# A change to a kernel

A Trainium2 kernel in raw Bass. Each change is traced through the code before it is run; then its result is given, and at the end why.

## The inputs

From the reference program:

~~~python
D_MODEL = 1024
BATCH = 1
SEQ = 128
DEPTH = 2
DEC_BATCH = 1
DEC_SEQ = 1024
PAST_LEN = 128
GRID_W = 64
N_EVEN = (DEPTH + 1) // 2
N_ODD = DEPTH // 2
EPS = 1e-6
W_A = D_MODEL
H_A = 8
BW_A = W_A // H_A
CONV_W = 4
LRU_C = 8.0
W_B = D_MODEL
G_B = 8
GW_B = W_B // G_B
IN_E = 2 * W_A + 2 * W_B
OUT_E = W_A + W_B
H_C = 8
DK_C = D_MODEL // H_C
DV_C = 2 * D_MODEL // H_C
QK_C = H_C * DK_C
W_C = H_C * DV_C
IN_O = 2 * QK_C + 3 * W_C + 4 * H_C
CHUNK = 128
kernel_name = 'hybrid_rglru_fourier_mlstm_step'
_drawn_inputs = setup_inputs
def setup_inputs(seed: int = 0) -> dict:
    key = jax.random.key(seed)
    ks = jax.random.split(key, 32)
    f32 = jnp.float32
    def nrm(k, shape, s):
        return jax.random.normal(k, shape, f32) * s
    u = jax.random.uniform(ks[0], (N_EVEN, 2, W_A), f32, 0.9, 0.999)
    a = u ** (1.0 / LRU_C)
    lru_lambda = jnp.log(a) - jnp.log1p(-a)
    b_if = jnp.concatenate([nrm(ks[1], (N_ODD, 2, 1, H_C), 0.1),
                            3.0 + 3.0 * jax.random.uniform(ks[2], (N_ODD, 2, 1, H_C), f32)], axis=2)
    return {
        'x_prompt': nrm(ks[3], (BATCH, SEQ, D_MODEL), 1.0),
        'x_sample': nrm(ks[4], (DEC_BATCH, DEC_SEQ, D_MODEL), 1.0),
        'c': nrm(ks[5], (DEC_BATCH, D_MODEL), 1.0),
        'state_lru': nrm(ks[6], (DEC_BATCH, N_EVEN, 2, W_A), 0.5),
        'state_mlstm_C': nrm(ks[7], (DEC_BATCH, N_ODD, 2, H_C, DK_C, DV_C), 0.05),
        'state_mlstm_n': nrm(ks[8], (DEC_BATCH, N_ODD, 2, H_C, DK_C), 0.5),
        'state_mlstm_m': jax.random.uniform(ks[9], (DEC_BATCH, N_ODD, 2, H_C), f32, 0.0, 2.0),
        'c_ctx': nrm(ks[10], (D_MODEL,), 1.0),
        'w_mod': nrm(ks[11], (DEPTH, D_MODEL, 3 * D_MODEL), 0.5 * D_MODEL ** -0.5),
        'b_mod': nrm(ks[12], (DEPTH, 3 * D_MODEL), 0.02),
        'g_pre': 1.0 + nrm(ks[13], (DEPTH, D_MODEL), 0.02),
        'g_post': 1.0 + nrm(ks[14], (DEPTH, D_MODEL), 0.02),
        'w_in_e': nrm(ks[15], (N_EVEN, D_MODEL, IN_E), D_MODEL ** -0.5),
        'conv_w': nrm(ks[16], (N_EVEN, CONV_W, W_A), CONV_W ** -0.5),
        'conv_b': nrm(ks[17], (N_EVEN, W_A), 0.02),
        'w_rg': nrm(ks[18], (N_EVEN, 2, H_A, BW_A, BW_A), BW_A ** -0.5),
        'b_rg': nrm(ks[19], (N_EVEN, 2, W_A), 0.02),
        'w_ig': nrm(ks[20], (N_EVEN, 2, H_A, BW_A, BW_A), BW_A ** -0.5),
        'b_ig': nrm(ks[21], (N_EVEN, 2, W_A), 0.02),
        'lru_lambda': lru_lambda,
        'w_four': nrm(ks[22], (N_EVEN, G_B, GW_B, GW_B), GW_B ** -0.5),
        'b_four': nrm(ks[23], (N_EVEN, W_B), 0.02),
        'w_out_e': nrm(ks[24], (N_EVEN, OUT_E, D_MODEL), OUT_E ** -0.5),
        'w_in_o': nrm(ks[25], (N_ODD, D_MODEL, IN_O), D_MODEL ** -0.5),
        'b_if': b_if,
        'w_out_o': nrm(ks[26], (N_ODD, W_C, D_MODEL), W_C ** -0.5),
    }
def setup_inputs(seed=0):
    import zlib
    import numpy as np
    out = dict(_drawn_inputs(seed))
    spreads = {}
    factors = {'state_mlstm_C': 8.0,
     'state_mlstm_n': 2.807,
     'state_mlstm_m': 4.761,
     'b_rg': 8.0,
     'b_ig': 6.779,
     'b_four': 6.792}
    for name, (base, spread) in spreads.items():
        noise = np.random.default_rng([zlib.crc32(name.encode()), seed]).standard_normal(out[name].shape)
        drawn = base * np.exp(spread * noise) if base else spread * noise
        out[name] = __import__('jax').numpy.asarray(drawn.astype(out[name].dtype))
    for name, factor in factors.items():
        out[name] = (out[name] * factor).astype(out[name].dtype)
    return out
~~~

## The kernel

This version passes the check below. Parts that the changes do not touch are left out, as marked.

~~~python
import numpy as np
import concourse.bass as bass
from concourse import mybir
F32, F32R = mybir.dt.float32, mybir.dt.float32r
ALU = mybir.AluOpType
ACT = mybir.ActivationFunctionType
ds = bass.ds
P = 128
D = 1024
KC = D // P
NCTX, NLAT = 128, 1024
T = NCTX + NLAT
NT = T // P
NJ, JW = 3, T // 3
H = 8
# ... lines 16 to 19 left out
LAT = NCTX + GAP
# ... lines 21 to 23 left out
    def __init__(self, eng, sem, base=0):
        self.eng, self.sem, self.base, self.n = eng, sem, base, 0
    def link(self, ins):
        ins.then_inc(self.sem, 1)
        self.n += 1
        self.eng.wait_ge(self.sem, self.base + self.n)
def build(nc, a, out):
    sem = nc.alloc_semaphore
    bottom = [(nc.sbuf_base + 31) // 32 * 32]
    def sb(name, shape, dt=F32, at=None):
        at = bottom if at is None else at
        t = nc.alloc_sbuf_tensor_at(name, list(shape), dt, offset=at[0])
        at[0] += (int(np.prod(shape[1:])) * 4 + 31) // 32 * 32
        assert at[0] <= nc.sbuf_usable_end, (name, at[0])
        return t
    h_at = bottom[0]
# ... lines 40 to 59 left out
    zone = bottom[0]
# ... lines 61 to 63 left out
    PS = nc.alloc_psum_tensor("psum_groups", [P, 2, 3, 512], F32)
    PX = nc.alloc_psum_tensor("psum_extra", [P, 2, 512], F32)
    y_dram = nc.dram_tensor("y_scratch", (16, P, T), F32).ap()
    x_dram = nc.dram_tensor("x_scratch", (T, D), F32).ap()
# ... lines 68 to 70 left out
    def w_load(sp, pair, slot, src):
        if not isinstance(pair, int) or pair >= 1:
            sp.wait_ge(w_lo, pair * 2 + slot - 1)
        sp.dma_start(WRAW[:, slot, :].rearrange("p (k n) -> p k n", k=src.shape[1]), src).then_inc(w_loaded[slot], 16)
# ... lines 75 to 82 left out
    def in_tile(w, col):
        return w.rearrange("(k p) n -> p k n", p=P)[:, :, ds(col, P)]
    def project(pe, pair, slot, group, hi, lo, k0=0, start=True, stop=True, ready=None, middle=None):
# ... lines 86 to 99 left out
    def project_group(pe, pair, slot, bank, g, hi, lo, k0=0, start=True, stop=True, ready=None, middle=None):
# ... lines 101 to 117 left out
    rows_in = [sem(f"x_rows_then_w_out_loaded_{k}") for k in range(KC)]
    normed, modulated, h_hi, h_lo = sem("x_normed"), sem("h_modulated"), sem("h_hi_ready"), sem("h_lo_ready")
    def modulate(eng, out, x, l, k, c):
        return eng.activation(out, x, ACT.Identity, scale=AM[:, l, k, c:c + 1], bias=SH[:, l, k, c:c + 1])
    mod_rest_ready, four_y_out, fourier_y_ready = sem("mod_rest_ready"), sem("fourier_y_stored"), sem("fourier_y_ready")
    mlstm_y_out, mlstm_evacuated, mlstm_turned_out = sem("y_stored"), sem("projection_evacuated"), sem("y_ready")
    mlstm_state_out = sem("context_state_stored")
    def setup_over(eng):
        eng.wait_ge(h_lo, KC)
    y_in = [[sem(f"{what}_loaded_{c}") for c in range(4)] for what in ("w_mod_then_y_tile_0", "y_tile_1")]
    Y_BASE = ((32, 16, 16, 16), (0, 0, 0, 0))
    yo_hi, yo_lo, y_used = sem("y_tile_hi_ready"), sem("y_tile_lo_ready"), sem("y_tile_used")
    wo_hi, wo_lo, first_lo = sem("w_out_hi_ready"), sem("w_out_lo_ready"), sem("first_operands_lo_ready")
# ... lines 131 to 135 left out
    diag_ready, x_turned = sem("x_rstd_diagonal_ready"), sem("x_turned_to_channels")
# ... lines 137 to 144 stand in the diff
    Y0LO = sb("y_tile_lo_0", [P, 2 * KC, P], F32R, at=stage_at)
    Y1HI = sb("y_tile_hi_1", [P, 2 * KC, P], F32R, at=stage_at)
    Y1RAW = sb("y_tile_raw_1", [P, 2 * KC, P], at=list(stage_at))
# ... lines 148 to 152 left out
    XR = sb("x_rows_residual", [P, 2, D], at=z)
    GAIN = sb("gain_rows_latent", [P, D], at=z)
    GAINC = [sb(f"gain_rows_context_{l}", [P, D], at=[(zone, h_at)[l] + 65536]) for l in range(2)]
# ... lines 156 to 203 stand in the diff
    def setup():
        XR = sb("x_rows", [P, NT, D], at=[h_at])
# ... lines 206 to 218 left out
        x_in = rows_in + [sem("x_loaded_8")]
# ... lines 220 to 229 left out
        def on_sync(sp):
# ... lines 231 to 332 left out
        def on_vector(dve):
# ... lines 334 to 362 left out
            for k in range(KC):
# ... lines 364 to 371 left out
                dve.tensor_tensor(HLO[:, k, :], TMP[:, k % 2, :], HHI[:, k, :].bitcast(F32), ALU.subtract).then_inc(h_lo, 1)
        return {"sync": on_sync, "gpsimd": on_gpsimd, "tensor": on_tensor, "scalar": on_scalar, "vector": on_vector}
# ... lines 374 to 386 stand in the diff
    mix_zone = [zone + scan_bytes]
# ... lines 388 to 409 left out
    S = sb("butterfly", [P, 2, 4, 2, P], at=mix_zone)
    M = sb("butterfly_mid", [P, 4, 2, P], at=mix_zone)
# ... lines 412 to 417 left out
    def lru():
# ... lines 419 to 426 left out
        A = sb("decay", [P, 2, TP], at=z)
# ... lines 428 to 434 left out
        y_ready, y_out = lru_y_ready, lru_y_out
        lam_steps, prm_ready = sem("lambda_abs_then_exp"), sem("lru_params_ready")
        scanned, summed, summed_ctx = sem("states_ready"), sem("states_added"), sem("context_y_ready")
# ... lines 438 to 685 left out
    def fourier():
# ... lines 687 to 692 left out
        y_out = four_y_out
        ua_out, ub_out, zb_out = (sem(s) for s in ("ua_ready", "ub_ready", "zb_ready"))
        y_ready = fourier_y_ready
# ... lines 696 to 698 left out
        def on_sync(sp):
            def w_mod_columns(q):
                if q:
                    sp.wait_ge(mod_part, q)
                src = a["w_mod"][0][:, 2 * D:3 * D] if q == 0 else a["w_mod"][1][:, (q - 1) * D:q * D]
# ... lines 704 to 718 left out
            for c in range(2):
                for n in range(2):
                    y_load(sp, 0, n, c)
            sp.wait_ge(y_out, 16 * 4)
            for n in range(2):
# ... lines 724 to 735 stand in the diff
                pool.dma_start(y_dram[ds(i + KC, 1)].rearrange("a p t -> p (a t)"), YT[:]).then_inc(y_out, 16)
            with pool.Fori(0, KC // 2 - 1) as m:
                for slot in range(2):
                    pool.wait_ge(cw_done, m * 2 + 1 + slot)
# ... lines 740 to 750 stand in the diff
            pe.wait_ge(table_in, 48)
# ... lines 752 to 849 left out
        def on_vector(dve):
# ... lines 851 to 887 left out
            def outputs(i, first):
                dve.wait_ge(f_done, i + 1)
                if first:
                    dve.wait_ge(lru_y_out, KC * 16)
                else:
                    dve.wait_ge(y_out, i * 16)
                b4 = B4[:, ds(i, 1)]
                by_k1 = "p (k2 k1) -> p k1 k2"
                dve.scalar_tensor_tensor(YT[:, 0:NCTX], PS[:, 1, 2, 0:P], b4, GZ[:, 0:NCTX], ALU.add, ALU.mult)
                ch.link(dve.scalar_tensor_tensor(
                    YT[:, NCTX:T].rearrange(by_k1, k1=8), PS[:, 1, 0:2, :].rearrange("p b (k n) -> p (b k) n", n=P), b4,
                    GZ[:, NCTX:T].rearrange(by_k1, k1=8), ALU.add, ALU.mult))
                dve.sem_inc(y_ready, 1)
# ... lines 901 to 913 left out
            for q in range(4):
                bias = BM[:, 0, 16:24] if q == 0 else BM[:, 1, 8 * q - 8:8 * q]
                src = PX[:, q // 2, q % 2 * 256:q % 2 * 256 + 256].rearrange("p (b j r) -> p j b r", b=2, j=4)[:, :, :, 0:2]
# ... lines 917 to 922 left out
            for l, at in ((0, 0), (1, 24)):
                ins = dve.tensor_tensor(GP[:, l], MD[:, at:at + 8, :], GN[:, 1, l, :].unsqueeze(2).to_broadcast([P, 8, 2]),
# ... lines 925 to 930 stand in the diff
        SEQ = 4 * KC
        def bank(n):
            return PS[:, 0, n % 3, :]
# ... lines 934 to 939 left out
        def out_half(t):
# ... lines 941 to 946 stand in the diff
                    sp.wait_ge(x_out, 16 * (NT * l + t - 1))
                    if l == 0:
                        sp.wait_ge(x_turned, t - 1)
                if l:
                    src = x_dram[t * P:(t + 1) * P, :]
                else:
                    src = a["x_prompt"][0] if t == 0 else a["x_sample"][0, (t - 1) * P:t * P, :]
                sp.dma_start(XR[:, t % 2, :], src).then_inc(mod_then_residual_in[t % 2], 16)
            def store_x(t):
                sp.wait_ge(x_pool, NT * l + t + 1)
                sp.wait_ge(x_ready, NT * l + t + 1)
                if l:
                    dst = out["y_prompt"][0] if t == 0 else out["y_sample"][0, (t - 1) * P:t * P, :]
                else:
                    dst = x_dram[t * P:(t + 1) * P, :]
# ... lines 962 to 968 stand in the diff
                    elif n + 2 == NS - 1:
                        sp.wait_ge(x_pool, NT * l + 2 * c + 1)
                        y_load(sp, l, n + 2, c)
# ... lines 972 to 984 left out
            if next_tiles:
                w_load(sp, *at_seq(SEQ + 2), next_tiles[2])
                w_load(sp, *at_seq(SEQ + 3), next_tiles[3])
# ... lines 988 to 1014 stand in the diff
                for c, dst in ((1, PX[:]), (0, PS[:, 1, 0:2, :])):
                    for k in range(KC):
                        ins = pe.matmul(dst[:, k // 4, k % 4 * P:(k % 4 + 1) * P],
                                        GP[:, l, k, c:c + 1].to_broadcast([P, P]), IDENT[:],
                                        start=True, stop=True, skip_group_check=True)
                    ins.then_inc(gain_rows, 1)
            def turn(t):
                pe.wait_ge(diag_ready, t + 1)
                for k in range(KC):
# ... lines 1024 to 1040 stand in the diff
                elif n >= NT + 3:
                    pe.wait_ge(scaled, 2 * (NT * l + t - 2))
# ... lines 1043 to 1053 stand in the diff
                def q_part(g):
                    return project_group(pe, *at_seq(SEQ + 1), PS[:, 0, g, 0:JW], g, h2hi, h2lo)
# ... lines 1056 to 1067 left out
        def on_scalar(act):
# ... lines 1069 to 1074 left out
            def second_half(t):
                used(act, l, NT + t, 3)
                act.wait_ge(*((x_ready, NT * l + t) if t else (half_out, NT * (l + 1))))
                act.activation(OUTB[:], bank(NT + t), ACT.Square, accum_out=SSB[:, t:t + 1]).then_inc(square_sum, 1)
# ... lines 1079 to 1081 left out
                act.activation(YSTD[:, t:t + 1], SSB[:, t:t + 1], ACT.Sqrt, scale=1.0 / D, bias=SSA[:, t:t + 1]).then_inc(y_std, 1)
            def square_x(t):
# ... lines 1084 to 1089 left out
                act.wait_ge(x_sum, t + 1)
                act.activation(XSTD[:, t:t + 1], SSX[:, t:t + 1], ACT.Sqrt, scale=1.0 / D, bias=EPSB[:]).then_inc(x_std, 1)
# ... lines 1092 to 1106 stand in the diff
            wo_split_hi(act, l, 1, 0)
            for c in range(4):
                y_split_hi(act, l, 3, c)
            for n in range(3, NS + 1):
                t = n - NT
                if t <= 0:
                    first_half(n - 1)
                    if n == 3:
# ... lines 1115 to 1118 left out
                        act.activation(GAIN[:].rearrange("p (b n) -> p b n", b=2), PS[:, 1, 0:2, :], ACT.Copy).then_inc(gain_ready, 1)
# ... lines 1120 to 1139 left out
        def on_vector(dve):
# ... lines 1141 to 1169 left out
                                      op).then_inc(h_arg, 1)
# ... lines 1171 to 1185 stand in the diff
            for n in range(3, NS + 1):
                t = n - NT
                if t <= 0:
                    for c in ((n - 2,) if n < 7 else (5, 6) if n == 7 else (7,) if n == 8 else ()):
                        wo_split_lo(dve, l, 1, c)
                    if t == 0:
                        dve.wait_ge(half_out, NT * (l + 1))
                        dve.tensor_scalar(SSA[:], SSA[:], 1.0 / D, EPS, ALU.mult, ALU.add).then_inc(mean_ready, 1)
# ... lines 1194 to 1208 left out
                if l == 0 and t >= 1:
# ... lines 1210 to 1216 stand in the diff
    QCOL, KCOL, VCOL, OCOL, ZCOL = 0, D, 2 * D, 4 * D, 6 * D
    SEQ0 = 33
    ROWS_N = 40
    rows_dram = nc.dram_tensor("gate_rows", (2, 2, H, T), F32).ap()
# ... lines 1221 to 1226 stand in the diff
        V0 = sb("v_rows_0", [P, NT, DV1], at=z)
# ... lines 1228 to 1231 left out
        GP_ROWS = sb("gate_products", [P, T], at=list(z))
# ... lines 1233 to 1243 left out
        BI, BF, M0 = (sb("row_" + n, [ROWS_N, 1], at=z) for n in ("b_i", "b_f", "m0"))
        MP, ME, DR, NM = (sb("chunk_" + n, [ROWS_N, NT], at=z) for n in ("m_before", "m_end", "decay", "m_new"))
# ... lines 1246 to 1255 left out
        IG, FG, E, S, S2, RST, M = (sb("rows_" + n, [ROWS_N, T], at=rows_z) for n in (
            "i", "f", "e", "s", "s2", "reset", "m"))
        WI, WK, B, DEL, A = IG, FG, E, S, RST
        parts = ((0, 0), (1, 32))
        small_in, rows_sb = sem("gate_small_loaded"), sem("gates_in_sbuf")
        cleared, moved, f_ready, exp_ready, args_ready, exps_ready, neg_ready = (sem(s) for s in (
            "rows_cleared", "rows_moved", "f_rows_ready", "exp_f_ready", "exponents_ready", "exponentials_ready",
            "max_rows_ready"))
# ... lines 1264 to 1268 left out
        KS_BANK = [BANK[2], BANK[3], BANK[4], BANK[0], BANK[1], BANK[2]]
        ROUNDS = [(0, 4), (4, 8), (8, 9)]
        mask_in, ones_ready = sem("causal_loaded"), sem("v_ones_ready")
        rows_in, carry_in, c_in = sem("max_rows_loaded"), sem("carry_rows_loaded"), sem("state_loaded")
        va_done, evacuated = sem("v_first_product"), mlstm_evacuated
        ks_done, ks_out = sem("k_and_scores_done"), sem("k_and_scores_evacuated")
        turned, post_out = sem("h_turned"), mlstm_turned_out
        y_out = mlstm_y_out
# ... lines 1277 to 1280 left out
        g_ready = sem("gate_ready")
        chain = sem("mlstm_dve_chain")
        def pair(j, n):
            if isinstance(j, int):
                return at_seq(SEQ0 + n if j == 0 else SEQ0 + 8 * j - 4 + n - (4 if j == H else 0))
            return j * 4 + (SEQ0 - 4 + n) // 2, (SEQ0 - 4 + n) % 2
        def jobs(j):
            return range(4) if isinstance(j, int) and j == 0 else range(4, 8) if isinstance(j, int) and j == H else range(8)
# ... lines 1289 to 1292 left out
        def tile_source(j, n):
            last = jobs(j)[-1]
            if n > last:
                return tile_source(j + 1, n - last - 1 + (4 if isinstance(j, int) and j == H - 1 else 0))
            if n in (2, 3):
                return v_tile(j, n - 2)
            if n < 2:
                return in_tile(w_o, j * P + (QCOL, KCOL)[n])
            return in_tile(w_o, j * DV + ((OCOL, ZCOL)[n % 2] + (n - 4) // 2 * P - DV))
        def run(eng, body, chained=None):
# ... lines 1303 to 1316 left out
        def on_sync(sp):
# ... lines 1318 to 1335 stand in the diff
                    for d in range(2):
# ... lines 1337 to 1340 left out
            def store_y(h):
                sp.wait_ge(post_out, h * 5 + 5)
                sp.dma_start(y_dram[ds(h * 2, 2)].rearrange("b p t -> p b t"),
                             G[:].rearrange("p (b t) -> p b t", b=2)).then_inc(y_out, 16)
            def load_weights_of(j, p, after=None, count=0):
                if after:
                    sp.wait_ge(after, count)
                sp.dma_start(DM[p][:], rows_dram[0, :, ds(j, 1)].rearrange("d h t -> (d h) t").partition_broadcast(P)
                             ).then_inc(rows_in, 16)
            def body(j, p, qkv, ml, post):
# ... lines 1351 to 1359 left out
                if ml:
                    sp.dma_start(QW[:], rows_dram[1, :, ds(h, 1)].rearrange("d h t -> (d h) t").partition_broadcast(P)
                                 ).then_inc(carry_in, 16)
                    with nc.allow_non_contiguous_dma("normalisers, one element per partition"):
                        for d in range(2):
                            sp.dma_start(C[:, d, 0:DV], a["state_mlstm_C"][0, 0, d, ds(h, 1)].rearrange("h k v -> k (h v)")
                                         ).then_inc(c_in, 16)
                            sp.dma_start(C[:, d, DV:DV1], a["state_mlstm_n"][0, 0, d, ds(h, 1)].rearrange("h k -> k h")
# ... lines 1368 to 1374 stand in the diff
                        store_y(h - 1)
                    if ml and n == max(first, 5):
# ... lines 1377 to 1394 stand in the diff
            for d, r in parts:
                pool.dma_start(rows_dram[0, d], M[r:r + H, :]).then_inc(m_stored, 16)
            with nc.allow_non_contiguous_dma("one element per partition"):
                for d, r in parts:
                    pool.dma_start(out["new_m"][0, 0, d].rearrange("(h o) -> h o", o=1), NM[r:r + H, 0:1]).then_inc(m_out, 16)
            pool.wait_ge(exps_ready, 4)
            for d, r in parts:
                pool.dma_start(rows_dram[1, d], WI[r:r + H, :]).then_inc(stored, 16)
                pool.dma_start(dec_dram[d], DR[r:r + H, :]).then_inc(stored, 16)
# ... lines 1404 to 1408 left out
        def on_tensor(pe):
# ... lines 1410 to 1472 left out
            def values(j, first, last, done, middle=None):
                for k in range(KC):
# ... lines 1475 to 1481 left out
                    for t in range(first, last):
                        n = t - first
                        dst = PS[:, 0, n // 2, n % 2 * DV:(n % 2 + 1) * DV]
# ... lines 1485 to 1492 left out
            def body(j, p, qkv, ml, post):
                h, q = j - 1, 1 - p
                def job(n, middle=None):
                    if n not in jobs(j) or isinstance(j, int) and j == 0 and n == 0:
                        return
                    if not isinstance(j, int) or j or n:
                        pe.wait_ge(evacuated, before(j, n))
                    if n == 2:
                        values(j, 0, 6, va_done, middle)
                    elif n == 3:
                        values(j, 6, 9, None)
                    else:
                        project(pe, *pair(j, n), 0, h2hi, h2lo, middle=middle)
                def steps(*some):
                    if ml:
                        for s in some:
                            step(h, q, s, post)
                def turn_before():
                    if post:
# ... lines 1512 to 1521 stand in the diff
                    job(2, turn_before)
                    steps(0)
                    job(3)
# ... lines 1525 to 1533 left out
                else:
                    job(4, turn_before)
                    steps(0)
                    job(5, lambda: steps(1))
                    steps(2)
# ... lines 1539 to 1545 stand in the diff
            group = PS[:, 0, :, 0:JW]
            rows = PS[:, 0].rearrange("p b (t n) -> p (b t) n", n=DV)
            def weights(j, p):
                act.wait_ge(d_args, j + 1)
                act.activation(DM[p][:], DM[p][:], ACT.Exp).then_inc(d_exp, 1)
            def body(j, p, qkv, ml, post):
# ... lines 1552 to 1563 stand in the diff
                    else:
                        projected(act, *pair(j, n))
# ... lines 1566 to 1573 left out
                    elif n in (4, 6):
                        if post or n == 6:
                            act.wait_ge(g_ready, j * 2 + ((n - 4) // 2 - 2))
                        ins = act.activation(by_bank(TO[:]), group, ACT.Tanh, scale=0.5)
                    else:
                        b = (n - 5) // 2
                        if b == 0 and post:
                            act.wait_ge(y_out, j * 16 - 16)
# ... lines 1582 to 1586 left out
                    if n == 0 and not ml:
                        act.wait_ge(f_ready, 1)
                        act.activation(E[:], FG[:], ACT.Abs).then_inc(f_abs, 1)
# ... lines 1590 to 1598 stand in the diff
            run(act, body)
        def on_vector(dve):
# ... lines 1601 to 1603 left out
            def forget_gates(between):
                dve.wait_ge(moved, 64)
                dve.wait_ge(small_in, 16 * 7)
                dve.tensor_scalar(FG[:], FG[:], BF[:, 0:1], None, ALU.add).then_inc(f_ready, 1)
                ch.link(dve.tensor_scalar(IG[:], IG[:], BI[:, 0:1], None, ALU.add))
                dve.wait_ge(f_ready, 1)
                dve.wait_ge(exp_ready, 1)
                log1p(dve, ch, E[:], S[:], S2[:], between)
                ch.link(dve.scalar_tensor_tensor(S[:], FG[:], 0.0, S[:], ALU.min, ALU.subtract))
                dve.tensor_tensor_scan(B[0:H, :], RST[0:H, :], S[0:H, :], 0.0, op0=ALU.mult, op1=ALU.add)
# ... lines 1614 to 1619 stand in the diff
                for t0, t1 in ((0, NCTX), (NCTX, T)):
                    for d, r in parts:
                        w = slice(t0, t1) if d == 0 else slice(t1 - 1, None if t0 == 0 else t0 - 1, -1)
                        first = 0.0 if t0 == 0 else M0[r:r + H, 0:1]
                        ins = dve.tensor_tensor_scan(M[r:r + H, w], DEL[r:r + H, w], A[r:r + H, w], first,
                                                     op0=ALU.add, op1=ALU.max)
                ch.link(ins)
                ch.link(dve.tensor_tensor(S2[:], B[:], M[:], ALU.add))
                dve.tensor_copy(MP[0:H, 1:2], M0[0:H, :])
                dve.tensor_copy(MP[32:40, 8:9], M0[32:40, :])
                dve.tensor_copy(MP[0:H, 2:9], S2[0:H, 255:T - 1:P])
                dve.tensor_copy(MP[32:40, 1:8], S2[32:40, 256::P])
                dve.tensor_copy(ME[0:H, :], M[0:H, P - 1::P])
                dve.tensor_copy(ME[32:40, :], M[32:40, 0::P])
                dve.tensor_copy(NM[0:H, 0:1], S2[0:H, P - 1:P])
                ch.link(dve.tensor_copy(NM[32:40, 0:1], S2[32:40, 0:1]))
                rows3 = "r (c n) -> r c n"
                spread = [ROWS_N, NT, P]
                dve.tensor_tensor(WI[:].rearrange(rows3, n=P), MP[:].unsqueeze(2).to_broadcast(spread),
                                  M[:].rearrange(rows3, n=P), ALU.subtract)
                dve.tensor_tensor(WK[:].rearrange(rows3, n=P), A[:].rearrange(rows3, n=P),
                                  ME[:].unsqueeze(2).to_broadcast(spread), ALU.subtract)
                ch.link(dve.tensor_tensor(DR[:], MP[:], ME[:], ALU.subtract))
                dve.sem_inc(args_ready, 1)
                ch.link(dve.tensor_scalar(M[:], M[:], -1.0, None, ALU.mult))
                dve.sem_inc(neg_ready, 1)
# ... lines 1646 to 1725 left out
            def gate(j, b):
# ... lines 1727 to 1729 left out
                dve.scalar_tensor_tensor(g, TO[:], 1.0, g, ALU.add, ALU.mult).then_inc(g_ready, 1)
            def body(j, p, qkv, ml, post):
                h, q = j - 1, 1 - p
                def split(n):
                    w_split_lo(dve, *pair(j, n))
                def steps(*some):
# ... lines 1736 to 1746 stand in the diff
                    weigh_k(h)
                    split(2)
# ... lines 1749 to 1766 left out
                else:
                    split(5)
                    weigh_k(h)
                    weigh_scores(h, q)
# ... lines 1771 to 1783 stand in the diff
                    self.before = ch.n
# ... lines 1785 to 1789 left out
                    ch.base, ch.n = 0, self.before + 2 * LINKS * (H // 2 - 2)
# ... lines 1791 to 1807 stand in the diff
            for phase in phases:
                phase["sync"](sp)
        @block.gpsimd
        def _(pool):
# ... lines 1812 to 1814 left out
        def _(pe):
# ... lines 1816 to 1818 left out
        def _(act):
# ... lines 1820 to 1822 left out
        def _(dve):
            for phase in phases:
                phase["vector"](dve)
def consts():
    b, k1, k2 = np.arange(P)[:, None, None], np.arange(8)[None, :, None], np.arange(P)[None, None, :]
# ... lines 1828 to 1854 left out
~~~

## The check

Each version is built for the chip and then run in the instruction-level simulator with its race detector on. The run must end, and the outputs must be finite and agree with the reference within bounds. A version can fail by a data race, a semaphore race, a deadlock, NaN or inf, wrong values, a read of memory that it has not written, or a refusal by the build. The simulator fills memory that was never written with NaN and refuses most reads of bytes that still belong to an earlier tile. The race detector takes semaphore waits and drains, with what follows from them, as order. Queue order serves between TensorE's matmuls and transposes, except in the row-tile case below; on another engine it does not order a compute instruction's write after an earlier compute instruction's read, whatever the distance. It also counts as data races, when nothing orders them, two engines on one PSUM bank and 32-partition quadrant, reads included; two matmuls from different row tiles of one tiling mode into one bank and quadrant; and two Pool instructions in which different Q7 cores both read or both write the same 16 partitions, the cores being counted from each operand's start partition. A wait on an engine's compute instruction covers its earlier compute instructions. Most reads of SBUF or PSUM bytes last written under another tensor's name are refused, padding included.

## Change 1, to the kernel above

~~~diff
--- before.py
+++ after.py
@@ -137,8 +137,18 @@
     h_arg, h2_hi, h2_lo = sem("h_in_psum"), sem("h2_hi_ready"), sem("h2_lo_ready")
     DH = D // 2
     NS = 2 * NT
-    WO = [sb(f"w_out_half_{b}", [P, KC, 2, 2 * DH], F32R, at=[(zone, h_at)[b]]) for b in range(2)]
-    WORAW = [sb(f"w_out_raw_{b}", [P, KC, 2, 2 * DH], at=[(zone, h_at)[b]]) for b in range(2)]
+    EARLY = 2
+    def wo_place(l, b, c):
+        if l and c < EARLY:
+            b = 1 - b
+        return (zone, h_at)[b] + c * 8 * D
+    WO = [[[sb(f"w_out_{l}_{b}_{c}", [P, 2, 2 * DH], F32R, at=[wo_place(l, b, c)]) for c in range(KC)]
+           for b in range(2)] for l in range(2)]
+    WORAW = [[[sb(f"w_out_raw_{l}_{b}_{c}", [P, 2 * DH], at=[wo_place(l, b, c) + 4 * D]) for c in range(KC)]
+              for b in range(2)] for l in range(2)]
+    first_at = [h_at + EARLY * 8 * D]
+    YF = sb("y_first", [P, 2, 2, 4, P], F32R, at=list(first_at))
+    YFRAW = sb("y_first_raw", [P, 2, 2, 4, P], at=first_at)
     Y0HI = [sb(f"y_tile_hi_0_{l}", [P, 2 * KC, P], F32R, at=[(h_at, zone)[l] + 65536]) for l in range(2)]
     stage_at = [h_at + 73728]
     Y0RAW = sb("y_tile_raw_0", [P, 2 * KC, P], at=list(stage_at))
@@ -156,48 +166,57 @@
     OUTB = sb("out_second_half", [P, DH], at=z)
     DIAG = sb("x_rstd_diagonal", [P, P], at=z)
     SSA, SSB, SSX, YSTD, XSTD = (sb("rows_" + n, [P, NT], at=z) for n in ("ssa", "ssb", "ssx", "ystd", "xstd"))
+    FIRST = [(0, 0), (1, 0), (0, 1), (1, 1), (2, 0), (2, 1), (0, 2), (1, 2), (2, 2), (0, 3), (1, 3), (2, 3)]
     def y_order(n, c):
-        return 2 * c + n if n < 2 else 4 * n + c
+        return FIRST.index((n, c)) if n < 3 else 4 * n + c
     def used(eng, l, n, c):
         eng.wait_ge(y_used, 4 * NS * l + y_order(n, c) + 1)
     def y_hi_at(l, n, c):
+        if l and n < 2 and c == 0:
+            return YF[:, n, 0]
         if n == NS - 1:
             return Y2[:, c, 0]
         return (Y1HI if n % 2 else Y0HI[l])[:, 4 * c:4 * c + 4, :]
     def y_lo_at(l, n, c):
+        if l and n < 2 and c == 0:
+            return YF[:, n, 1]
         if n == NS - 1:
             return Y2[:, c, 1]
         return (Y1LO if n % 2 else Y0LO)[:, 4 * c:4 * c + 4, :]
-    def y_raw_at(n, c):
+    def y_raw_at(l, n, c):
+        if l and n < 2 and c == 0:
+            return YFRAW[:, n, 1]
         if n == NS - 1:
             return Y2RAW[:, c, 1]
         return (Y1RAW if n % 2 else Y0RAW)[:, 4 * c:4 * c + 4, :]
     def y_load(sp, l, n, c):
         src = y_dram[4 * c:4 * c + 4].rearrange("k p t -> p k t")[:, :, n % NT * P:(n % NT + 1) * P]
-        sp.dma_start(y_raw_at(n, c), src).then_inc(y_in[n % 2][c], 16)
+        sp.dma_start(y_raw_at(l, n, c), src).then_inc(y_in[n % 2][c], 16)
     def y_split_hi(act, l, n, c):
         act.wait_ge(y_in[n % 2][c], Y_BASE[n % 2][c] + 16 * (NT * l + n // 2 + 1))
-        act.activation(y_hi_at(l, n, c), y_raw_at(n, c), ACT.Copy).then_inc(yo_hi, 1)
+        act.activation(y_hi_at(l, n, c), y_raw_at(l, n, c), ACT.Copy).then_inc(yo_hi, 1)
     def y_split_lo(eng, l, n, c):
         eng.wait_ge(yo_hi, 4 * NS * l + y_order(n, c) + 1)
-        first = n < 2 and c == 0
-        eng.tensor_tensor(y_lo_at(l, n, c), y_raw_at(n, c), y_hi_at(l, n, c).bitcast(F32), ALU.subtract
-                          ).then_inc(first_lo if first else yo_lo, 1)
+        eng.tensor_tensor(y_lo_at(l, n, c), y_raw_at(l, n, c), y_hi_at(l, n, c).bitcast(F32), ALU.subtract
+                          ).then_inc(yo_lo, 1)
     def y_split(eng, l, n, c):
-        eng.wait_ge(yo_lo, (4 * NS - 2) * l + y_order(n, c) - 1)
+        eng.wait_ge(yo_lo, 4 * NS * l + y_order(n, c) + 1)
     def wo_load(sp, l, b, c):
         src = (a["w_out_e"], a["w_out_o"])[l][0].rearrange("(k p) n -> p k n", p=P)[:, 2 * c:2 * c + 2, b * DH:(b + 1) * DH]
-        sp.dma_start(WORAW[b][:, c, 1].rearrange("p (k n) -> p k n", k=2), src).then_inc(rows_in[c], 16)
+        sp.dma_start(WORAW[l][b][c][:].rearrange("p (k n) -> p k n", k=2), src).then_inc(rows_in[c], 16)
     def wo_split_hi(act, l, b, c):
         act.wait_ge(rows_in[c], 16 * (2 * l + b + 2))
-        act.activation(WO[b][:, c, 0], WORAW[b][:, c, 1], ACT.Copy).then_inc(wo_hi, 1)
+        act.activation(WO[l][b][c][:, 0], WORAW[l][b][c][:], ACT.Copy).then_inc(wo_hi, 1)
     def wo_split_lo(eng, l, b, c):
         eng.wait_ge(wo_hi, KC * (2 * l + b) + c + 1)
-        first = b == 0 and c < 4
-        eng.tensor_tensor(WO[b][:, c, 1], WORAW[b][:, c, 1], WO[b][:, c, 0].bitcast(F32), ALU.subtract
+        first = l == 0 and b == 0 and c < 4
+        eng.tensor_tensor(WO[l][b][c][:, 1], WORAW[l][b][c][:], WO[l][b][c][:, 0].bitcast(F32), ALU.subtract
                           ).then_inc(first_lo if first else wo_lo, 1)
     def wo_split(eng, l, b, c):
-        eng.wait_ge(wo_lo, (2 * KC - 4) * l + KC * b + c - 3)
+        if l == 0 and b == 0 and c < 4:
+            eng.wait_ge(first_lo, c + 1)
+        else:
+            eng.wait_ge(wo_lo, 2 * KC * l + KC * b + c - 3)
     def outputs_over(eng):
         eng.wait_ge(x_out, 16 * NT)
         eng.wait_ge(h2_lo, NT)
@@ -374,13 +393,15 @@
     def log1p(dve, ch, E, S, S2, between=None):
         ch.link(dve.tensor_scalar(S, E, 2.0, None, ALU.add))
         ch.link(dve.reciprocal(S, S))
+        if between:
+            between("inverted")
         ch.link(dve.tensor_tensor(S, S, E, ALU.mult))
         ch.link(dve.tensor_tensor(S2, S, S, ALU.mult))
         ch.link(dve.tensor_scalar(E, S2, 1.0 / 17, None, ALU.mult))
         for m in range(7, 0, -1):
             ch.link(dve.scalar_tensor_tensor(E, E, 1.0 / (2 * m + 1), S2, ALU.add, ALU.mult))
-            if between:
-                between(m)
+        if between:
+            between("summed")
         ch.link(dve.scalar_tensor_tensor(E, E, 1.0, S, ALU.add, ALU.mult))
         ch.link(dve.tensor_scalar(S, E, 2.0, None, ALU.mult))
     scan_bytes = 4 * ((4 * 2 * TP + 31) // 32 * 32)
@@ -724,12 +745,17 @@
                 y_load(sp, 0, n, 2)
             sp.wait_ge(y_ready, KC)
             wo_load(sp, 0, 0, 4)
+            for c in range(2):
+                used(sp, 0, 0, c)
+                y_load(sp, 0, 2, c)
             sp.wait_ge(y_out, 16 * KC)
             wo_load(sp, 0, 0, 5)
             for n in range(2):
                 y_load(sp, 0, n, 3)
             for c in range(6, KC):
                 wo_load(sp, 0, 0, c)
+            used(sp, 0, 0, 2)
+            y_load(sp, 0, 2, 2)
         def on_gpsimd(pool):
             def store_y(i):
                 pool.wait_ge(y_ready, i + 1)
@@ -740,11 +766,9 @@
                     pool.dma_start(WF[:, slot, :], a["w_four"][0][ds(m * 2 + 2 + slot, 1)].rearrange("a p n -> p (a n)")
                                    ).then_inc(wf_in[slot], 16)
                     store_y(m * 2 + slot)
-            store_y(KC - 2)
             for c in range(4):
                 wo_split_lo(pool, 0, 0, c)
-            for n in range(2):
-                y_split_lo(pool, 0, n, 0)
+            store_y(KC - 2)
             store_y(KC - 1)
             pool.wait_ge(y_out, 16 * KC)
         def on_tensor(pe):
@@ -925,6 +949,8 @@
                                         ALU.mult)
             ch.link(ins)
             dve.sem_inc(mod_rest_ready, 1)
+            for n in range(2):
+                y_split_lo(dve, 0, n, 0)
             outputs(KC - 1, False)
         return {"sync": on_sync, "gpsimd": on_gpsimd, "tensor": on_tensor, "scalar": on_scalar, "vector": on_vector}
     def outputs(l, next_tiles):
@@ -941,6 +967,27 @@
             return OUTA[:, t + 1, :]
         def gain(t):
             return GAINC[l] if t == 0 else GAIN
+        def products(pe, n, k):
+            b, c = n // NT, k // 4
+            if k % 4 == 0:
+                y_split(pe, l, n, c)
+            y_hi, y_lo = y_hi_at(l, n, c)[:, k % 4, :], y_lo_at(l, n, c)[:, k % 4, :]
+            w = [WO[l][b][k // 2][:, part, k % 2 * DH:(k % 2 + 1) * DH] for part in range(2)]
+            for m, (y, part) in enumerate(((y_hi, 0), (y_lo, 0), (y_hi, 1))):
+                ins = pe.matmul(bank(n), y, w[part], start=k == 0 and m == 0, stop=k == 2 * KC - 1 and m == 2)
+            if k % 4 == 3:
+                ins.then_inc(y_used, 1)
+        def first_products(pe, k0, k1):
+            if l and k0 == 0:
+                pe.wait_ge(mlstm_evacuated, 8 * H)
+            for k in range(k0, k1):
+                if k % 2 == 0:
+                    wo_split(pe, l, 0, k // 2)
+                for n in range(2):
+                    products(pe, n, k)
+        def alone(pe, k0, k1):
+            for k in range(k0, k1):
+                products(pe, 2, k)
         def on_sync(sp):
             def load_residual(t):
                 if t >= 2:
@@ -962,7 +1009,7 @@
                 sp.dma_start(dst, XR[:, t % 2, :]).then_inc(x_out, 16)
             for n in range(NS):
                 t = n - NT
-                for c in range(4):
+                for c in range(3 if n == 0 else 0, 4):
                     if n + 2 < NS - 1:
                         used(sp, l, n, c)
                         y_load(sp, l, n + 2, c)
@@ -988,27 +1035,11 @@
             else:
                 sp.wait_ge(x_out, 16 * NT * (l + 1))
         def on_gpsimd(pool):
-            if l:
-                wo_split_lo(pool, l, 0, 0)
-                for n in range(2):
-                    y_split_lo(pool, l, n, 0)
-                for c in range(1, 4):
-                    wo_split_lo(pool, l, 0, c)
             for t in range(NT):
                 pool.wait_ge(mod_then_residual_in[t % 2], 16 * (2 + (NT + 1 - t % 2) // 2 * l + t // 2))
                 pool.wait_ge(scaled, 2 * (NT * l + t) + 1)
                 pool.tensor_tensor(XR[:, t % 2, 0:DH], out_half(t), XR[:, t % 2, 0:DH], ALU.add).then_inc(x_pool, 1)
         def on_tensor(pe):
-            def products(n, k):
-                b, c = n // NT, k // 4
-                if k % 4 == 0 and (n >= 2 or c):
-                    y_split(pe, l, n, c)
-                y_hi, y_lo = y_hi_at(l, n, c)[:, k % 4, :], y_lo_at(l, n, c)[:, k % 4, :]
-                w = [WO[b][:, k // 2, part, k % 2 * DH:(k % 2 + 1) * DH] for part in range(2)]
-                for m, (y, part) in enumerate(((y_hi, 0), (y_lo, 0), (y_hi, 1))):
-                    ins = pe.matmul(bank(n), y, w[part], start=k == 0 and m == 0, stop=k == 2 * KC - 1 and m == 2)
-                if k % 4 == 3:
-                    ins.then_inc(y_used, 1)
             def spread_gain():
                 pe.wait_ge(mod_rest_ready, 1)
                 pe.wait_ge(*((mlstm_turned_out, 5 * H) if l else (fourier_y_ready, KC)))
@@ -1024,17 +1055,13 @@
                     ins = pe.matmul(h_view(t)[:, k, :], XR[:, t % 2, k * P:(k + 1) * P], DIAG[:],
                                     start=True, stop=True, skip_group_check=True)
                 ins.then_inc(x_turned, 1)
-            if l:
-                pe.wait_ge(mlstm_evacuated, 8 * H)
-            pe.wait_ge(first_lo, 10 if l else 6)
-            for k in range(2 * KC):
-                if k == 4 and l:
-                    pe.wait_ge(first_lo, 12)
-                if k >= KC and k % 2 == 0:
-                    wo_split(pe, l, 0, k // 2)
-                for n in range(2):
-                    products(n, k)
-            for n in range(2, NS):
+            first_products(pe, *((6, 8) if l else (0, 8)))
+            alone(pe, 0, 8)
+            for c in (2, 3):
+                first_products(pe, 4 * c, 4 * c + 4)
+                alone(pe, 4 * c, 4 * c + 4)
+            spread_gain()
+            for n in range(3, NS):
                 t = n - NT
                 if 3 <= n < NT + 3:
                     pe.wait_ge(half_out, NT * l + n - 2)
@@ -1043,11 +1070,9 @@
                 for k in range(2 * KC):
                     if n == NT and k % 2 == 0:
                         wo_split(pe, l, 1, k // 2)
-                    products(n, k)
+                    products(pe, n, k)
                     if k == 11 and l == 0 and t >= 1:
                         turn(t - 1)
-                if n == 2:
-                    spread_gain()
             if next_tiles:
                 def gates_part(g):
                     return project_group(pe, *at_seq(SEQ), PS[:, 1, g, 0:JW], g, h2hi, h2lo)
@@ -1092,15 +1117,14 @@
             def next_h(t):
                 act.wait_ge(h_arg, 2 * t + 2)
                 act.activation(h_cols(H2HI, t), h_view(t), ACT.Copy).then_inc(h2_hi, 1)
-            for c in range(4):
-                if l or c >= 2:
+            for n, c in FIRST[:-1]:
+                if l and c == 0 and n < 2:
+                    continue
+                if n == 0 and (l or c >= 2):
                     wo_split_hi(act, l, 0, 2 * c)
-                for n in range(2):
-                    y_split_hi(act, l, n, c)
-                if l or c >= 2:
+                y_split_hi(act, l, n, c)
+                if n == 1 and (l or c >= 2):
                     wo_split_hi(act, l, 0, 2 * c + 1)
-            for c in range(3):
-                y_split_hi(act, l, 2, c)
             first_half(0)
             y_split_hi(act, l, 2, 3)
             first_half(1)
@@ -1171,15 +1195,12 @@
             def rest_of_h(t):
                 dve.wait_ge(h2_hi, t + 1)
                 dve.tensor_tensor(h_cols(H2LO, t), h_view(t), h_cols(H2HI, t).bitcast(F32), ALU.subtract).then_inc(h2_lo, 1)
-            for c in range(1, 4):
-                if c >= 2:
+            for n, c in FIRST[6 if l else 2:]:
+                if n == 0 and c >= 2:
                     wo_split_lo(dve, l, 0, 2 * c)
-                for n in range(2):
-                    y_split_lo(dve, l, n, c)
-                if c >= 2:
+                y_split_lo(dve, l, n, c)
+                if n == 1 and c >= 2:
                     wo_split_lo(dve, l, 0, 2 * c + 1)
-            for c in range(4):
-                y_split_lo(dve, l, 2, c)
             wo_split_lo(dve, l, 1, 0)
             for c in range(4):
                 y_split_lo(dve, l, 3, c)
@@ -1210,7 +1231,8 @@
                     modulate_h(t - 1)
             if l == 0:
                 rest_of_h(NT - 1)
-        return {"sync": on_sync, "gpsimd": on_gpsimd, "tensor": on_tensor, "scalar": on_scalar, "vector": on_vector}
+        return {"sync": on_sync, "gpsimd": on_gpsimd, "tensor": on_tensor, "scalar": on_scalar, "vector": on_vector,
+                "first_products": first_products}
     w_o = a["w_in_o"][0]
     DK, DV = P, 2 * P
     DV1 = DV + 1
@@ -1221,6 +1243,7 @@
     dec_dram = nc.dram_tensor("decay_rows", (2, H, NT), F32).ap()
     def v_tile(j, half):
         return w_o.rearrange("(k p) n -> p k n", p=P)[:, 4 * half:4 * half + 4, ds(j * DV + VCOL, DV)]
+    last_outputs = outputs(1, None)
     def mlstm():
         z = [h_at]
         by_parity = [(sb(f"q_t_{p}", [P, T], at=z), sb(f"k_t_{p}", [P, T], at=z)) for p in range(1)]
@@ -1318,18 +1341,20 @@
             outputs_over(sp)
             sp.dma_start(MK[:], a["causal"]).then_inc(mask_in, 16)
             sp.dma_start(RST[:], a["reset"]).then_inc(small_in, 16)
+            w_load(sp, *pair(0, 3), tile_source(0, 3))
             sp.wait_ge(cleared, 1)
+            sp.wait_ge(rows_sb, 1)
+            for d, r in parts:
+                for n, dst in enumerate((IG, FG)):
+                    first = P - 4 * H + (2 * d + n) * H
+                    sp.dma_start(dst[r:r + H, :], GP_ROWS[first:first + H, :]).then_inc(moved, 16)
+            sp.wait_ge(cleared, 2)
             with nc.allow_non_contiguous_dma("vectors, one element per partition"):
                 for d, r in parts:
                     sp.dma_start(BI[r:r + H, :], a["b_if"][0, d, 0].rearrange("(h o) -> h o", o=1)).then_inc(small_in, 16)
                     sp.dma_start(BF[r:r + H, :], a["b_if"][0, d, 1].rearrange("(h o) -> h o", o=1)).then_inc(small_in, 16)
                     sp.dma_start(M0[r:r + H, :], a["state_mlstm_m"][0, 0, d].rearrange("(h o) -> h o", o=1)
                                  ).then_inc(small_in, 16)
-            sp.wait_ge(rows_sb, 1)
-            for d, r in parts:
-                for n, dst in enumerate((IG, FG)):
-                    first = P - 4 * H + (2 * d + n) * H
-                    sp.dma_start(dst[r:r + H, :], GP_ROWS[first:first + H, :]).then_inc(moved, 16)
             def context_state(h):
                 sp.wait_ge(c_ready, h * 8 + 1)
                 with nc.allow_non_contiguous_dma("normalisers, one element per partition"):
@@ -1368,7 +1393,12 @@
                                          ).then_inc(c_in, 16)
                 if qkv and ml:
                     load_weights_of(j, p)
-                first = jobs(j)[0] + (4 if ml and not post else 2 if ml else 3)
+                if not qkv:
+                    for c in range(EARLY):
+                        wo_load(sp, 1, 0, c)
+                    for n in range(2):
+                        y_load(sp, 1, n, 0)
+                first = jobs(j)[0] + (4 if ml and not post else 2 if ml else 4)
                 for n in range(first, jobs(j)[-1] + (3 if qkv else 1)):
                     w_load(sp, *pair(j, n), tile_source(j, n))
                     if post and n == max(first, 4):
@@ -1377,18 +1407,25 @@
                         context_state(h)
             run(sp, body)
             projected(sp, *pair(H, 7))
-            wo_load(sp, 1, 0, 0)
-            for c in range(3):
-                sp.wait_ge(y_out, 16 * (2 * c + 2))
-                for n in range(2):
-                    y_load(sp, 1, n, c)
-                wo_load(sp, 1, 0, 2 * c + 1)
-                wo_load(sp, 1, 0, 2 * c + 2)
-            wo_load(sp, 1, 0, KC - 1)
+            sp.wait_ge(y_out, 16 * 6)
+            wo_load(sp, 1, 0, 2)
+            for n in range(2):
+                y_load(sp, 1, n, 1)
+            wo_load(sp, 1, 0, 3)
+            wo_load(sp, 1, 0, 4)
+            for n in range(2):
+                y_load(sp, 1, n, 2)
+            for c in range(5, KC):
+                wo_load(sp, 1, 0, c)
+            for c in range(2):
+                used(sp, 1, 0, c)
+                y_load(sp, 1, 2, c)
             store_y(H - 1)
             sp.wait_ge(y_out, 16 * H)
             for n in range(2):
                 y_load(sp, 1, n, 3)
+            used(sp, 1, 0, 2)
+            y_load(sp, 1, 2, 2)
             sp.wait_ge(cc_out, 64 * H)
         def on_gpsimd(pool):
             pool.wait_ge(neg_ready, 1)
@@ -1512,10 +1549,12 @@
                         turn_h(h - 1, True)
                 job(0)
                 if ml and not post:
+                    job(1)
                     gates_to_tokens()
                 if ml:
                     k_and_scores(h, q, post, range(0, 3))
-                job(1)
+                if not ml or post:
+                    job(1)
                 if ml:
                     k_and_scores(h, q, post, range(3, 6))
                 if qkv:
@@ -1539,7 +1578,12 @@
                     job(6, lambda: steps(3))
                     steps(4)
                     job(7, lambda: steps(5))
-                    steps(6, 7, 8)
+                    steps(6)
+                    last_outputs["first_products"](pe, 0, 2)
+                    steps(7)
+                    last_outputs["first_products"](pe, 2, 4)
+                    steps(8)
+                    last_outputs["first_products"](pe, 4, 6)
             run(pe, body)
             turn_h(H - 1, False)
         def on_scalar(act):
@@ -1552,12 +1596,6 @@
                 h = j - 1
                 if ml:
                     w_split_hi(act, *pair(j, jobs(j)[0] + 1))
-                if ml and not post:
-                    act.wait_ge(args_ready, 1)
-                    act.activation(WI[:], WI[:], ACT.Exp).then_inc(exps_ready, 1)
-                    act.activation(E[:], S2[:], ACT.Exp, scale=-1.0).then_inc(exps_ready, 1)
-                    act.activation(WK[:], WK[:], ACT.Exp).then_inc(exps_ready, 1)
-                    act.activation(DR[:], DR[:], ACT.Exp).then_inc(exps_ready, 1)
                 for n in jobs(j):
                     if n == 2:
                         act.wait_ge(va_done, j + 1)
@@ -1590,9 +1628,20 @@
                         act.wait_ge(f_abs, 1)
                         act.activation(E[:], E[:], ACT.Exp, scale=-1.0).then_inc(exp_ready, 1)
                     if n == 0 and ml and not post:
+                        act.wait_ge(args_ready, 1)
+                        act.activation(WI[:], WI[:], ACT.Exp).then_inc(exps_ready, 1)
+                        act.activation(E[:], S2[:], ACT.Exp, scale=-1.0).then_inc(exps_ready, 1)
+                        act.activation(WK[:], WK[:], ACT.Exp).then_inc(exps_ready, 1)
+                        act.activation(DR[:], DR[:], ACT.Exp).then_inc(exps_ready, 1)
+                    if n == 1 and ml and not post:
                         weights(h, 1 - p)
                     if qkv and ml and n == 6:
                         weights(j, p)
+                    if not qkv and n == 4:
+                        for c in range(EARLY):
+                            wo_split_hi(act, 1, 0, c)
+                        for t in range(2):
+                            y_split_hi(act, 1, t, 0)
             w_split_hi(act, *pair(0, 1))
             outputs_over(act)
             act.activation(by_bank(GP_ROWS[96:128, :]), PS[96:128, 1, :, 0:JW], ACT.Copy).then_inc(rows_sb, 1)
@@ -1614,6 +1663,7 @@
                 ch.link(dve.tensor_tensor_scan(B[32:40, ::-1], RST[32:40, ::-1], S[32:40, ::-1], 0.0, op0=ALU.mult,
                                                op1=ALU.add))
                 ch.link(dve.memset(DEL[:], 0.0))
+                between("added")
                 ch.link(dve.tensor_tensor(A[:], IG[:], B[:], ALU.subtract))
                 dve.tensor_copy(DEL[0:H, 256::P], B[0:H, 255:T - 1:P])
                 ch.link(dve.tensor_copy(DEL[32:40, 255:T - 1:P], B[32:40, 256::P]))
@@ -1736,11 +1786,12 @@
                     for s in some:
                         step(h, s, post)
                 if not ml:
-                    forget_gates(lambda m: split(2) if m == 6 else split(3) if m == 2 else None)
-                    split(4)
+                    split(2)
+                    forget_gates(lambda at: split({"inverted": 3, "summed": 4, "added": 5}[at]))
                 elif qkv:
-                    split(1)
-                    if not post:
+                    if post:
+                        split(1)
+                    else:
                         token_scalars()
                         exponents(h, q)
                         dve.memset(V[1][:, :, DV:DV1].rearrange("p t o -> p (t o)"), 1.0).then_inc(ones_ready, 1)
@@ -1771,13 +1822,22 @@
                     finish_y(h - 1)
                     steps(0)
                     split(6)
+                    wo_split_lo(dve, 1, 0, 0)
                     steps(1, 2)
                     split(7)
+                    wo_split_lo(dve, 1, 0, 1)
                     gate(j, 0)
                     steps(3, 4)
+                    for t in range(2):
+                        y_split_lo(dve, 1, t, 0)
                     steps(5, 6)
+                    wo_split_lo(dve, 1, 0, 2)
+                    steps(7)
+                    for t in range(2):
+                        y_split_lo(dve, 1, t, 1)
+                    steps(8)
+                    wo_split_lo(dve, 1, 0, 3)
                     gate(j, 1)
-                    steps(7, 8)
             LINKS = 60
             class Heads:
                 def start(self):
@@ -1791,17 +1851,21 @@
             w_split_lo(dve, *pair(0, 1))
             outputs_over(dve)
             dve.memset(V[0][:, :, DV:DV1].rearrange("p t o -> p (t o)"), 1.0)
-            for t in (IG, FG, BI, BF, M0, M, MP, ME, NM):
-                ins = dve.memset(t[:], 0.0)
-            ch.link(ins)
-            dve.sem_inc(cleared, 1)
+            for some in ((IG, FG), (BI, BF, M0, M, MP, ME, NM)):
+                for t in some:
+                    ins = dve.memset(t[:], 0.0)
+                ch.link(ins)
+                dve.sem_inc(cleared, 1)
             dve.wait_ge(mask_in, 16)
             run(dve, body, Heads())
+            for c in range(2):
+                y_split_lo(dve, 1, 2, c)
+            dve.wait_ge(g_ready, 2 * H)
             finish_y(H - 1)
         return {"sync": on_sync, "gpsimd": on_gpsimd, "tensor": on_tensor, "scalar": on_scalar, "vector": on_vector}
     gate_col = a["w_in_o"].shape[2] - P
     phases = [setup(), lru(), fourier(),
-              outputs(0, [in_tile(w_o, gate_col), in_tile(w_o, 0), in_tile(w_o, D), v_tile(0, 0)]), mlstm(), outputs(1, None)]
+              outputs(0, [in_tile(w_o, gate_col), in_tile(w_o, 0), in_tile(w_o, D), v_tile(0, 0)]), mlstm(), last_outputs]
     with nc.Block() as block:
         @block.sync
         def _(sp):
~~~

### Trace

1. Hunks in order.
 - `WO`/`WORAW` become one tensor per piece. `wo_place` moves layer 1 pieces 0 and 1, and `YF`/`YFRAW` are new at `h_at+16384`.
 - `FIRST` orders the y tiles; `first_lo` keeps four layer-0 pieces only.
 - `log1p` calls `between` by name.
 - Fourier: sync loads tile 2, pool order changes, DVE splits y (0,0) and (1,0).
 - `outputs`: `products` and `first_products` are hoisted, `alone` is added, `spread_gain` comes later, pool splits are gone.
 - mLSTM: two `cleared` steps, moved loads, early w_out/y loads, PE products between steps 6 and 8, moved exponentials, DVE splits, a `g_ready` wait.

2. Space. A piece is 2·1024·4 = 8192 bytes, so piece c starts at base + 8192c, raw at +4096, as the old array did. `YF` takes 2·2·4·128·4 = 8192 bytes, `h_at+16384` to `h_at+24576`. Nothing grows past old extents. Raw bytes are written and read as `WORAW`/`YFRAW`, hi and lo as `WO`/`YF`; lo replaces raw in one elementwise instruction.

3. Do layer 1's second-half pieces hit live bytes? b=1, c=0,1 go to `zone`, where b=0 starts at c=2, so no overlap. b=1, c=2 covers `YF`. Sync has passed `used(sp, 1, 0, 2)`, y_used ≥ 72+7, before outputs(1), and that count follows (0,0) and (1,0). Closed.

4. y_used order. PE finishes k=3: (0,0), (1,0); k=7: (0,1), (1,1); `alone(0,8)`: (2,0), (2,1); then (0,2), (1,2), (2,2), (0,3), (1,3), (2,3). That is `FIRST`. The layer-1 calls 0-2, 2-4, 4-6, 6-8 keep it.

5. Lo counts. Layer 0 `wo_lo`: pieces 4 to 7 and eight more, 12. Waits: piece 4 gives 1, b=1 c=0 gives 5, layer 1 piece 0 gives 13. DVE issues layer 1 as 0,1,2,3, then 4 to 7 through `FIRST[6:]`. `yo_lo` is DVE only, 72 per layer; layer 1 runs (0,0),(1,0),(0,1),(1,1), then (2,0),(2,1), then the rest. Pool gives `first_lo` 1 to 4 for `c + 1`. All match.

6. Act in layer 1: hi of pieces 0,1 and y (0,0),(1,0) at n=4; the outputs loop skips those y tiles and does 2, (0,1), (1,1), 3, (2,0)... `wo_hi` and `yo_hi` stay in order.

7. Fourier deadlock? DVE waits yo_hi ≥ 2 before `outputs(KC - 1)`, and act makes those first in outputs(0). Those y loads sit before sync's `y_ready` wait. Act's Fourier tail is left out; nothing printed makes it wait for the last `y_ready`. Pool's four splits now precede `store_y(KC - 2)` and need wo_hi ≥ 4, whose loads are partly left out. Sync's `used(sp,0,0,0)` needs PE k=3, fed by pool first_lo 2 and DVE. `used` for (0,2), value 7, follows loads of pieces 4, 5; (2,2) comes later in act. No cycle in the printed lines.

8. PSUM in layer 0. Tile 2 now writes `PS[:,0,2]` sooner. PE first passes `y_split` of (2,0), a DVE split after DVE's whole Fourier part, itself behind act's hi copy after act's Fourier part. Earlier readers of that bank are covered. Tile 3 still waits `half_out`.

9. Sync in outputs starts n=0 at c=3; tiles (2,0..2) are loaded once, earlier. y_in[0][0] for (2,0) is raised after y_used, hence after act's wait for (0,0), so no semaphore race.

10. mLSTM start. `w_load(pair(0,3))` is sequence 36, pair 18 slot 0, and waits w_lo ≥ 35, raised by the split of `pair(0,1)` before `cleared`. Sync takes n=4,5 (sequences 37, 38), waiting 36 and 37. DVE does `split(2)`, then 3 "inverted", 4 "summed", 5 "added". Sequence 38 is `pair(1,1)`, which explains the missing `split(1)` in the first ml body. Its hi copy opens act's body 1, after job 3, which needs only split 3. `cleared` 1 covers IG and FG, 2 the rest; both links wait for completion.

11. Exponentials cycle? Act evacuates job 0 of body 1, then waits `args_ready`, which DVE makes in body 0. PE job 1 needs that evacuation and the finished split; `gates_to_tokens` then has its exponentials. `weights` waits d_args after act's n=1 evacuation, which needs PE job 1 alone. No loop. Where `q_t_1` lies beside the row buffers is left out.

12. Early loads. Body 8 loads to `h_at`..+24576, holding `q_t_0`, `k_t_0` (4608 each), `V0` (9252) and part of `DM0`. Body 8 has p=0, q=1, so head 7 uses parity 1. Head 6's last parity-0 reads must precede; sync's lines 1351-1359 before the head-7 state and carry-row loads are left out. Those loads reuse head 6's buffers, so some wait there must exist, but its reach is not shown. The y tiles 0 to 3 are heads 0 and 1, long stored: act waits y_out of older heads before refilling G, and sync's later `post_out` wait follows that.

13. PE between steps. `first_products(0,2)` waits evacuated ≥ 64, so banks 0 and 1 of group 0 are free. DVE's splits of pieces 0, 1 and y (0,0), (1,0) precede step 5. Piece 2 needs act past job 7, whose middle is step 5, already served by DVE; act's n=6 needs g_ready 15, from `gate(j, 0)`. DVE then gives y (0,1), (1,1) before step 8, before PE asks at k=4.

14. Tail cycle? DVE splits (2,1) before `finish_y(H - 1)`. That needs sync's `used(0,1)`, y_used 75, hence PE k=7, after `turn_h(H - 1, False)`. If turn_h waited on `post_out` from that same finish_y, it would hang. The turned head has 2·1152 = 2304 columns, five banks, and five `post_out` per head; group 1 with PX gives five banks outside group 0. One bank per piece needs no such wait, though its lines are left out. Sync's `store_y(H - 1)` follows `used(0,1)`, so it adds no dependency to the other side.

15. `gate(j, 1)` now comes last with no linked steps after it; `dve.wait_ge(g_ready, 2 * H)` asks 16, the total over eight bodies. `spread_gain` still waits 5·H turned pieces before PX and PS[:,1].

16. Counts, order and overlays agree. The riskiest new accesses are the early writes at `h_at`, for which parity closes head 7 and a hidden sync wait must close head 6, and the tail wait of step 14, closed by five banks for five pieces. The forecast is a pass, with a hang the leading alternative.

Verdict before the run: it passes the check (chance of passing: 72 in 100).

### Result

The version passed the check. It also gave the right result on a Trainium2 chip.

## Why change 1 passed

A near version failed with a data race:

~~~text
RaceCondition: Single-core race (core 0)
READ(out_gate_199) without proper synchronization with prior op WRITE(out_gate_199) which is DVE instruction #1507, but this READ is only synchronized with DVE instructions through #1506.
[cut]
~~~

From that version to this one:

~~~diff
--- before.py
+++ after.py
@@ -1861,4 +1861,5 @@
             for c in range(2):
                 y_split_lo(dve, 1, 2, c)
+            dve.wait_ge(g_ready, 2 * H)
             finish_y(H - 1)
         return {"sync": on_sync, "gpsimd": on_gpsimd, "tensor": on_tensor, "scalar": on_scalar, "vector": on_vector}
~~~

The weakest place is the tail of `mlstm` on VectorE. The change moves `gate(j, 1)` behind `steps(7, 8)`, so the last body ends with a write of the gate tile that increments `g_ready` and has no wait after it. The two `y_split_lo(dve, 1, 2, c)` that follow wait on `yo_hi`. ScalarE raises that semaphore, and the highest `g_ready` count its printed lines need by then is 15, from `gate(j, 0)`.

Before the change, `gate(j, 1)` stood ahead of `steps(7, 8)`. The linked waits in those steps likely covered it; their bodies are left out.

The line that keeps order is `dve.wait_ge(g_ready, 2 * H)`. Bodies 1 to 8 run two gates each, so 16 is reached only when the last gate has completed. The near version differs by that line alone. Its message reports a READ of `out_gate_199` synchronized through DVE #1506, while the write is #1507. That pair is likely the final gate write and the read in `finish_y(H - 1)`.

The deciding rule is a skill page's: VectorE program order and its DRAIN do not make a same-engine read-after-write safe. The page also measured that one intervening DVE op removes the stale read, and four stand between here. Harm from the near version on the chip is therefore unclear and not run.

The trace in hindsight. Step 15 decided it: nothing linked follows the gate, and the wait asks 16, the full total. It did not name the gate tile that `finish_y` reads, and step 16 ranked other places as riskier.

Step 1 is false: "`spread_gain` comes later"; it follows tile 2's last product before and after. Its "PE products between steps 6 and 8" is also inexact: the third call, `first_products(pe, 4, 6)`, comes after step 8. Step 10 is false: "needs only split 3"; `v_tile` gives half the k range per tile, so values need splits 2 and 3.

Steps 7, 11, 12 and 14 leaned on left-out lines; "must exist" and "One bank per piece" were guesses. The passing run settles that no hang occurs there and that the checker finds the early writes at `h_at` ordered.

To carry over. When a VectorE write that relied on later linked steps becomes the last instruction of a body, check that VectorE waits for its full semaphore count or for a later VectorE compute instruction, or drains, before reading those bytes.
